# A change to a kernel

A Trainium2 kernel in Tile. Each change is traced through the code before it is run; then its result is given, and at the end why.

## The inputs

From the reference program:

~~~python
D_MODEL = 2048
BATCH = 1
SEQ = 256
DEPTH = 2
N_HEADS = 8
HEAD_DIM = 128
ATTN_W = N_HEADS * HEAD_DIM
CONV_CH = D_MODEL // 2
CONV_K = 31
FFN_HIDDEN = ((8 * D_MODEL // 3 + 255) // 256) * 256
PLE_DIM = 256
Q_BLOCK = 128
EPS = 1e-6
IN_COLS = 2 * CONV_CH + 3 * ATTN_W + N_HEADS + 2 * D_MODEL
NEG_INF = -1e30
kernel_name = "hybrid_conformer_fox_gated_trunk"
_drawn_inputs = setup_inputs
def setup_inputs(seed: int = 0) -> dict:
    key = jax.random.key(seed)
    ks = jax.random.split(key, 20)
    f32 = jnp.float32
    def w(k, shape, fan_in):
        return jax.random.normal(k, shape, f32) * (fan_in ** -0.5)
    def gain(k, shape):
        return 1.0 + 0.02 * jax.random.normal(k, shape, f32)
    return {
        "x": jax.random.normal(ks[0], (BATCH, SEQ, D_MODEL), f32),
        "p": jax.random.normal(ks[1], (DEPTH, BATCH, SEQ, PLE_DIM), f32),
        "norm_mix_g": gain(ks[2], (DEPTH, D_MODEL)),
        "w_in": w(ks[3], (DEPTH, D_MODEL, IN_COLS), D_MODEL),
        "b_forget": 2.0 + 0.1 * jax.random.normal(ks[4], (DEPTH, N_HEADS), f32),
        "conv_w": w(ks[5], (DEPTH, CONV_K, CONV_CH), CONV_K),
        "conv_b": 0.02 * jax.random.normal(ks[6], (DEPTH, CONV_CH), f32),
        "conv_ln_g": gain(ks[7], (DEPTH, CONV_CH)),
        "conv_ln_b": 0.02 * jax.random.normal(ks[8], (DEPTH, CONV_CH), f32),
        "w_conv_out": w(ks[9], (DEPTH, CONV_CH, D_MODEL), CONV_CH),
        "w_attn_out": w(ks[10], (DEPTH, ATTN_W, D_MODEL), ATTN_W),
        "w_out": w(ks[11], (DEPTH, D_MODEL, D_MODEL), D_MODEL),
        "norm_ffn_g": gain(ks[12], (DEPTH, D_MODEL)),
        "w_gate_up": w(ks[13], (DEPTH, D_MODEL, 2 * FFN_HIDDEN), D_MODEL),
        "w_down": w(ks[14], (DEPTH, FFN_HIDDEN, D_MODEL), FFN_HIDDEN),
        "norm_ple_g": gain(ks[15], (DEPTH, D_MODEL)),
        "w_ple_gate": w(ks[16], (DEPTH, D_MODEL, D_MODEL), D_MODEL),
        "w_ple_proj": w(ks[17], (DEPTH, PLE_DIM, D_MODEL), PLE_DIM),
        "final_g": gain(ks[18], (D_MODEL,)),
    }
def setup_inputs(seed=0):
    import zlib
    import numpy as np
    out = dict(_drawn_inputs(seed))
    spreads = {}
    factors = {'norm_mix_g': 4.308,
     'b_forget': 3.949,
     'conv_b': 3.081,
     'conv_ln_g': 5.787,
     'conv_ln_b': 6.8,
     'norm_ffn_g': 3.315,
     'norm_ple_g': 8.0,
     'final_g': 2.844}
    for name, (base, spread) in spreads.items():
        noise = np.random.default_rng([zlib.crc32(name.encode()), seed]).standard_normal(out[name].shape)
        drawn = base * np.exp(spread * noise) if base else spread * noise
        out[name] = __import__('jax').numpy.asarray(drawn.astype(out[name].dtype))
    for name, factor in factors.items():
        out[name] = (out[name] * factor).astype(out[name].dtype)
    return out
~~~

## The kernel

This version passes the check below.

~~~python
import math
from collections import deque
from contextlib import ExitStack
import concourse.bass as bass
import concourse.tile as tile
from concourse import mybir
from concourse._compat import with_exitstack
from concourse.masks import make_identity
F32 = mybir.dt.float32
F32R = mybir.dt.float32r
AF = mybir.ActivationFunctionType
ALU = mybir.AluOpType
AX = mybir.AxisListType
P = 128
D = 2048
S = 256
L = 2
H = 8
HD = 128
CH = 1024
CK = 31
FF = 5632
EPS = 1e-6
NEG = -1e30
KD = D // P
KC = CH // P
N4 = D // 512
NV = 3 * KD + KC * CK + 3 * KC
FFN_PARTS = (3, 4, 4)
PAIRS = 28
WARM = 10
RAWS = 8
FAST = (2, 1)
CONV = 7
PAUSE = 2 * CONV, lambda: None
GLU, VALUE, KEY, QUERY, GATE_A, GATE_B = (0, 2), (4, 5), (6, 8), (7, 9), 10, 14
@with_exitstack
def trunk(ctx, tc, xT, xR, pT, wI, wF, wC, wA, wOut, wGU, wD, wPG, wPP, vec, bF, gF, out):
    nc = tc.nc
    pool = lambda name, bufs, **kw: ctx.enter_context(tc.tile_pool(name=name, bufs=bufs, **kw))
    const = pool("const", 1)
    pairs = pool("pairs", PAIRS)
    raws = pool("raws", RAWS)
    whs = pool("whs", 5)
    wls = pool("wls", 5)
    tmps = pool("tmps", 4)
    keep = pool("keep", 2)
    pmm = pool("pmm", 2, space=bass.MemoryType.PSUM)
    pms = pool("pms", 4, space=bass.MemoryType.PSUM)
    act, dve, pe = nc.scalar, nc.vector, nc.tensor
    uid = iter(range(1 << 30))
    def pair(dtype=F32):
        return pairs.tile([P, 2, 512], dtype, tag="pair", name=f"pair{next(uid)}")
    def tmp():
        return tmps.tile([P, 512], F32, tag="tmp", name=f"tmp{next(uid)}")
    def small(n=2):
        return keep.tile([P, 16], F32, tag="small", name=f"small{next(uid)}", bufs=8)[:, :n]
    def bank_mm():
        return pmm.tile([P, 2, 512], F32, tag="mm", name=f"mm{next(uid)}")
    def bank_ms():
        return pms.tile([P, 512], F32, tag="ms", name=f"ms{next(uid)}")
    turns = deque()
    tasks = deque()
    background = deque()
    credit = [0]
    def run():
        for _ in range(len(turns)):
            turns.popleft()()
        if tasks:
            tasks.popleft()()
    def fill(n):
        credit[0] += n
        while background and credit[0] > 0:
            cost, op = background.popleft()
            credit[0] -= cost
            op()
        if not background:
            credit[0] = 0
    xt = const.tile([P, 2, D], F32, tag="xt", name="xt")
    vecs = const.tile([P, L * NV], F32, tag="vecs", name="vecs")
    bfs = const.tile([P, L, H], F32, tag="bfs", name="bfs")
    ident = const.tile([P, P], F32, tag="ident", name="ident")
    make_identity(nc, ident)
    ones = const.tile([P, P], F32, tag="ones", name="ones")
    nc.gpsimd.memset(ones, 1.0)
    inv_c = const.tile([P, 1], F32, tag="inv_c", name="inv_c")
    nc.gpsimd.memset(inv_c, 1.0 / CH)
    mean_c = const.tile([P, P], F32, tag="mean_c", name="mean_c")
    nc.gpsimd.memset(mean_c, 1.0 / CH)
    mhalf = const.tile([P, 2], F32, tag="mhalf", name="mhalf")
    nc.gpsimd.memset(mhalf, -0.5)
    upper = const.tile([P, S], F32, tag="upper", name="upper")
    nc.gpsimd.memset(upper, 1.0)
    nc.gpsimd.affine_select(
        out=upper[:, :P], in_=upper[:, :P], compare_op=ALU.is_ge, fill=0.0, base=0,
        pattern=[[1, P]], channel_multiplier=-1,
    )
    cmask = const.tile([P, S], F32, tag="cmask", name="cmask")
    nc.gpsimd.memset(cmask, 0.0)
    nc.gpsimd.affine_select(
        out=cmask[:, P:], in_=cmask[:, P:], compare_op=ALU.is_ge, fill=NEG, base=0,
        pattern=[[-1, P]], channel_multiplier=1,
    )
    nident = const.tile([P, P], F32R, tag="nident", name="nident")
    lf = const.tile([P, 2, P], F32, tag="lf", name="lf")
    nc.gpsimd.memset(lf, 0.0)
    def fetch(src):
        raw = raws.tile([P, 2, 512], F32, tag="raw", name=f"raw{next(uid)}")
        nc.sync.dma_start(raw.rearrange("p k n -> p (k n)"), src)
        return raw
    def split(raw):
        h = whs.tile([P, 2, 512], F32R, tag="wh", name=f"wh{next(uid)}")
        l = wls.tile([P, 2, 512], F32R, tag="wl", name=f"wl{next(uid)}")
        act.activation(h, raw, AF.Copy)
        dve.tensor_tensor(l, raw, h.bitcast(F32), op=ALU.subtract)
        recent[0] = h
        return h, l
    recent = [None]
    def fetch_first(src, hook):
        parts = []
        for half in range(2):
            raw = raws.tile([P, 2, 512], F32, tag="raw", name=f"raw{next(uid)}")
            h = whs.tile([P, 2, 512], F32R, tag="wh", name=f"wh{next(uid)}")
            l = wls.tile([P, 2, 512], F32R, tag="wl", name=f"wl{next(uid)}")
            c = half * 1024
            if half == 0:
                for k in range(2):
                    nc.scalar.dma_start(raw[:, k, :], src[:, k * 512 : (k + 1) * 512])
                warm()
                hook()
            else:
                nc.sync.dma_start(raw.rearrange("p k n -> p (k n)"), src[:, c : c + 1024])
            for k in range(2):
                act.activation(h[:, k, :], raw[:, k, :], AF.Copy)
                dve.tensor_tensor(l[:, k, :], raw[:, k, :], h[:, k, :].bitcast(F32), op=ALU.subtract)
            parts.append((h, l))
        return parts
    class Sum:
        def __init__(self, n, bank):
            self.n, self.left, self.bank = n, n, bank
        @property
        def t(self):
            return self.bank()
        def add(self, xh, xl, wh, wl):
            start = self.left == self.n
            self.left -= 1
            pe.matmul(self.t, lhsT=xh, rhs=wh, start=start, stop=False)
            pe.matmul(self.t, lhsT=xh, rhs=wl, start=False, stop=False)
            pe.matmul(self.t, lhsT=xl, rhs=wh, start=False, stop=self.left == 0)
    def once(make):
        made = []
        def get():
            if not made:
                made.append(make())
            return made[0]
        return get
    def sums_of_blocks(n1, n2=None):
        t = once(bank_mm)
        return t, Sum(n1, lambda: t()[:, 0, :]), Sum(n1 if n2 is None else n2, lambda: t()[:, 1, :])
    def plain(sums, xs, k0, parts, blocks=range(2)):
        h, l = parts
        for kk in range(2):
            for b in blocks:
                xh, xl = xs[k0 + kk]
                sums[b].add(xh(b), xl(b), h[:, kk, :], l[:, kk, :])
    def await_x(xs, ks):
        while not all(k in xs for k in ks):
            assert turns or tasks
            run()
    def chunk(groups, xs, hook=None):
        n = sum(len(ks) for _, ks in groups)
        if n == 2:
            sums = [Sum(n, once(bank_ms)) for _ in range(2)]
        else:
            t, *sums = sums_of_blocks(n)
        for src, ks in groups:
            if hook is not None:
                parts = fetch_first(src, hook)
                hook = None
            else:
                parts = [split(fetch(src[:, o * 512 : (o + 2) * 512])) for o in range(0, len(ks), 2)]
            await_x(xs, ks)
            for j, p in enumerate(parts):
                plain(sums, xs, ks[2 * j], p)
            run()
            fill(CONV)
        return t() if n > 2 else [b.t for b in sums]
    def fast_chunks(fast, w1, w2, xs, ks, first, by_block=None):
        nf, nk = 2 * len(fast), 4 * len(ks)
        p1, q5, q6, q7 = (Sum(nf, once(bank_ms)) for _ in range(4))
        c1, c11, c12 = sums_of_blocks(nf + nk)
        c2, c21, c22 = sums_of_blocks(nf + nk, nk)
        left = deque()
        for w, sums in ((w1, (c11, c12)), (w2, (c21, c22))):
            for g, k0 in enumerate(ks):
                for half in range(2):
                    left.append((w[len(fast) + g][:, half * 1024 : (half + 1) * 1024], sums, k0 + 2 * half))
        state = dict(quiet=True)
        def go(n=1):
            for _ in range(n):
                src, sums, k0 = left.popleft()
                parts = split(fetch(src))
                await_x(xs, (k0, k0 + 1))
                plain(sums, xs, k0, parts)
                fill(CONV // 2 + len(left) % 2)
                if not state["quiet"]:
                    run()
        def product(to, operand, raw):
            h, l = split(raw)
            xh, xl = operand
            for kk in range(2):
                to.add(xh(kk), xl(kk), h[:, kk, :], l[:, kk, :])
        add = lambda o, a, b: dve.tensor_tensor(o, a, b, op=ALU.add)
        sub = lambda o, a, b: dve.tensor_tensor(o, a, b, op=ALU.subtract)
        u1, u2 = pair(), pair()
        for g, f in enumerate(fast):
            a11, sm = fetch(w1[g][:, :1024]), fetch(w2[g][:, :1024])
            nc.gpsimd.dma_start(sm.rearrange("p k n -> p (k n)"), w1[g][:, :1024], accum_op=ALU.add)
            a22, a12 = fetch(w2[g][:, 1024:]), fetch(w1[g][:, 1024:])
            product(p1, f(B11), a11)
            product(c21, f(N4X), a22)
            go()
            product(c11, f(B21), a12)
            if len(left) > 2 * len(ks):
                go()
            product(q7, f(T3), sm)
            add(sm, sm, a22)
            product(q6, f(T2), sm)
            sub(a11, sm, a11)
            product(q5, f(M1), a11)
            add(a12, a12, sm)
            product(c12, f(B22), a12)
        act.activation(u1[:, 0, :], p1.t, AF.Copy)
        sub(u1[:, 1, :], u1[:, 0, :], q6.t)
        add(u2[:, 0, :], u1[:, 1, :], q7.t)
        add(u1[:, 1, :], u1[:, 1, :], q5.t)
        add(u2[:, 1, :], u2[:, 0, :], q5.t)
        state["quiet"] = False
        go(len(left) - 2 * len(ks))
        add(u1, u1, c1())
        first(u1)
        if by_block is None:
            go(len(left))
            sub(u2, c2(), u2)
            return u2
        go(len(left) - 4)
        held = [(split(fetch(src)), k0) for src, _, k0 in left]
        for b, c in enumerate((c21, c22)):
            for parts, k0 in held:
                plain([c, c], xs, k0, parts, [b])
            sub(u2[:, b, :], c.t, u2[:, b, :])
            by_block(b, u2)
    def by_four(w, n=N4):
        return [(w[g], range(4 * g, 4 * g + 4)) for g in range(n)]
    def halves(o, src, scale=None):
        hi, lo = o[..., :S], o[..., S:]
        if scale is None:
            act.activation(hi, src, AF.Copy)
            dve.tensor_tensor(lo, src, hi.bitcast(F32), op=ALU.subtract)
        else:
            act.activation(hi, src, AF.Copy, scale=scale)
            dve.scalar_tensor_tensor(lo, src, scale, hi.bitcast(F32), op0=ALU.mult, op1=ALU.subtract)
    def turned(src):
        for half in range(2):
            pt = bank_ms()
            for kk in range(2):
                for b in range(2):
                    c = (2 * half + kk) * P
                    pe.transpose(pt[:, kk * S + b * P : kk * S + (b + 1) * P], src(b)[:, c : c + P], ident)
            yield half, pt.rearrange("p (k s) -> p k s", k=2)
    def by_blocks(o):
        return (lambda b: o[:, b * P : (b + 1) * P]), (lambda b: o[:, S + b * P : S + (b + 1) * P])
    B11, B12, B21, B22, M1, T2, T3, N4X = range(8)
    class Fast:
        def __init__(self):
            self.f = [pair().rearrange("p a (n k s) -> p (a n) k s", n=2, k=2) for _ in range(2)]
        def take(self, half, pt, gains=None):
            src = pt.rearrange("p k (b s) -> p b k s", b=2)
            to = self.f[0][:, 2 * half : 2 * half + 2]
            if gains is None:
                act.activation(to, src, AF.Copy)
            else:
                for kk in range(2):
                    act.activation(to[:, :, kk, :], src[:, :, kk, :], AF.Copy, scale=gains[kk])
            if half == 1:
                self.make()
        def make(self):
            f = lambda n: self.f[n // 4][:, n % 4]
            sub = lambda o, a, b, op: dve.tensor_tensor(f(o), f(a), f(b), op=op)
            sub(M1, B11, B12, ALU.subtract)
            sub(T2, M1, B22, ALU.add)
            sub(T3, B22, B12, ALU.subtract)
            sub(N4X, B21, T2, ALU.subtract)
            self.h, self.l = [], []
            for t in self.f:
                h, l = (pair(F32R).rearrange("p a b -> p (a b)") for _ in range(2))
                t = t.rearrange("p n k s -> p (n k s)")
                act.activation(h, t, AF.Copy)
                dve.tensor_tensor(l, t, h.bitcast(F32), op=ALU.subtract)
                self.h.append(h.rearrange("p (n k s) -> p n k s", n=4, k=2))
                self.l.append(l.rearrange("p (n k s) -> p n k s", n=4, k=2))
            self.f = None
        def __call__(self, which):
            h, l = self.h[which // 4][:, which % 4], self.l[which // 4][:, which % 4]
            return (lambda kk: h[:, kk, :]), (lambda kk: l[:, kk, :])
        def column_tiles(self):
            for k in range(4):
                j, kk = divmod(k, 2)
                yield (
                    lambda b, j=j, kk=kk: self.h[0][:, 2 * j + b, kk, :],
                    lambda b, j=j, kk=kk: self.l[0][:, 2 * j + b, kk, :],
                )
        def both(self):
            for k in range(4):
                j, kk = divmod(k, 2)
                yield self.h[0][:, 2 * j : 2 * j + 2, kk, :], self.l[0][:, 2 * j : 2 * j + 2, kk, :]
    def operand(xs, k0, src, fast=None):
        for half, pt in turned(src):
            if fast is not None:
                fast.take(half, pt)
                continue
            o = pair(F32R)
            halves(o, pt)
            for kk in range(2):
                xs[k0 + 2 * half + kk] = by_blocks(o[:, kk, :])
        if fast is not None:
            xs.update(zip(range(k0, k0 + 4), fast.column_tiles()))
    class Norm:
        def __init__(self, gcol, fast=0):
            self.gcol, self.xs, self.tiles = gcol, {}, {}
            self.fast = [Fast() for _ in range(fast)]
            self.ss = small(8)
        def gain(self, k):
            return vecs[:, self.gcol + k : self.gcol + k + 1]
        def squares(self, n, blocks=range(2)):
            for b in blocks:
                act.activation(
                    tmp(), xt[:, b, n * 512 : (n + 1) * 512], AF.Square,
                    accum_out=self.ss[:, b * 4 + n : b * 4 + n + 1],
                )
        def turn(self, n):
            for half, pt in turned(lambda b: xt[:, b, n * 512 : (n + 1) * 512]):
                if n < len(self.fast):
                    self.fast[n].take(half, pt, [self.gain(4 * n + 2 * half + kk) for kk in range(2)])
                    if half == 1:
                        self.xs.update(zip(range(4 * n, 4 * n + 4), self.fast[n].column_tiles()))
                    continue
                o = pair(F32R)
                for kk in range(2):
                    k = 4 * n + 2 * half + kk
                    halves(o[:, kk, :], pt[:, kk, :], self.gain(k))
                    self.tiles[k] = o[:, kk, :]
                    self.xs[k] = by_blocks(self.tiles[k])
        def finish(self, blocks=2, b=0):
            if b == 0:
                self.rt = keep.tile([P, 2], F32, tag="rt", name=f"rt{next(uid)}", bufs=3)
            ms = small(blocks)
            ss = self.ss[:, 4 * b : 4 * (b + blocks)]
            dve.tensor_reduce(ms, ss.rearrange("p (b n) -> p b n", b=blocks), axis=AX.X, op=ALU.add)
            dve.tensor_scalar(ms, ms, 1.0 / D, EPS, op0=ALU.mult, op1=ALU.add)
            nc.gpsimd.tensor_tensor(self.rt[:, b : b + blocks], ms, mhalf[:, :blocks], op=ALU.pow)
        def r(self, b):
            return self.rt[:, b : b + 1]
    def advance(norm, n):
        norm.squares(n)
        turns.append(lambda: norm.turn(n))
        if n == N4 - 1:
            norm.finish()
    def rstd_c(q):
        ps = [bank_ms() for _ in range(2)]
        ms = small()
        for b in range(2):
            pe.matmul(ps[b][:, :1], lhsT=q[:, b * P : (b + 1) * P], rhs=inv_c, start=True, stop=True)
        for b in range(2):
            dve.tensor_scalar(ms[:, b : b + 1], ps[b][:, :1], EPS, None, op0=ALU.add)
        rt = small()
        nc.gpsimd.tensor_tensor(rt, ms, mhalf, op=ALU.pow)
        ps2 = bank_ms()
        dg = tmp()
        dve.tensor_scalar(dg[:, :P], ident, rt[:, 0:1], None, op0=ALU.mult)
        act.activation(dg[:, P:S], ident, AF.Copy, scale=rt[:, 1:2])
        pe.matmul(ps2[:, :S], lhsT=ones, rhs=dg[:, :S], start=True, stop=True)
        rb = keep.tile([P, S], F32, tag="lsum", name=f"rb{next(uid)}", bufs=1)
        act.activation(rb, ps2[:, :S], AF.Copy)
        return rb
    norm = Norm(0)
    xin = [pair() for _ in range(4)]
    def load_x(q, lo=0, hi=4):
        nc.sync.dma_start(
            xin[q].rearrange("p a b -> p (a b)")[:, lo * S : hi * S],
            xT[:, 4 * q + lo : 4 * q + hi, :].rearrange("p k s -> p (k s)"),
        )
    def take(q, lo=0, hi=4):
        for k in range(lo, hi):
            if k % 2 == 0:
                o = pair(F32R)
                norm.tiles[4 * q + k], norm.tiles[4 * q + k + 1] = o[:, 0, :], o[:, 1, :]
            norm.xs[4 * q + k] = by_blocks(norm.tiles[4 * q + k])
            halves(
                norm.tiles[4 * q + k], xin[q].rearrange("p a b -> p (a b)")[:, k * S : (k + 1) * S],
                norm.gain(4 * q + k),
            )
    load_x(0, 0, 2)
    nc.sync.dma_start(vecs[:, :KD], vec[:, :KD])
    def warm():
        act.activation(small(), ones[:, :2], AF.Copy)
        t = bank_ms()
        for _ in range(WARM):
            pe.matmul(t[:, :P], lhsT=ones, rhs=ones, start=True, stop=True)
    def hook():
        load_x(0, 2, 4)
        take(0)
    def early():
        norm.fast = [Fast()]
        for j in range(2):
            norm.fast[0].take(
                j, xin[0][:, j, :].rearrange("p (k s) -> p k s", k=2), [norm.gain(2 * j + kk) for kk in range(2)]
            )
        norm.xs.update(enumerate(norm.fast[0].column_tiles()))
    def rest(q):
        def go():
            take(q)
            load_x(q + 1) if q < 3 else None
            turns.append(rest(q + 1) if q < 3 else lambda: late(0))
        return go
    def late(b):
        if b < 2:
            act.activation(xt[:, b, :1], recent[0][:, 0, :1], AF.Copy)
            nc.sync.dma_start(xt[:, b, :], xR[:, b, :])
            turns.append(lambda: late(b + 1))
            return
        nc.sync.dma_start(vecs[:, KD:], vec[:, KD:])
        nc.sync.dma_start(bfs, bF.rearrange("l h -> (l h)").partition_broadcast(P))
        for n in range(N4):
            norm.squares(n)
        norm.finish()
        turns.append(early)
    for i in range(L):
        base = i * NV
        g_ffn, g_ple, c_w = base + KD, base + 2 * KD, base + 3 * KD
        c_b = c_w + KC * CK
        c_lg, c_lb = c_b + KC, c_b + 2 * KC
        col = lambda n: vecs[:, n : n + 1]
        def project(c, hook=None):
            return chunk(by_four(wI[i, c]), norm.xs, hook)
        u, cv = [], []
        def conv_ops(cs):
            for j in range(CK):
                for c in cs:
                    def op(c=c, j=j):
                        w = col(c_w + c * CK + j)
                        if j == 0:
                            dve.tensor_scalar(
                                cv[c], u[c][:, :S], w, col(c_b + c), op0=ALU.mult, op1=ALU.add
                            )
                        else:
                            dve.scalar_tensor_tensor(
                                cv[c], u[c][:, j : j + S], w, cv[c], op0=ALU.mult, op1=ALU.add,
                            )
                    yield 1, op
        def conv_in(hh, us):
            for half, pt in turned(lambda b: us[:, b, :]):
                for kk in range(2):
                    c = len(u)
                    uc = pairs.tile([P, 2, 512], F32, tag="pair", name=f"pair{next(uid)}") if c % 3 == 0 else None
                    if uc is not None:
                        conv_in.tile = uc.rearrange("p a b -> p (a b)")
                    uc = conv_in.tile[:, (c % 3) * 320 : (c % 3) * 320 + CK - 1 + S]
                    nc.gpsimd.memset(uc[:, : CK - 1], 0.0)
                    act.activation(uc[:, CK - 1 :], pt[:, kk, :], AF.Copy)
                    u.append(uc)
                    if c % 4 == 0:
                        conv_in.out = pair()
                    cv.append(conv_in.out[:, (c % 4) // 2, (c % 2) * S : (c % 2 + 1) * S])
                c = len(u)
                background.extend(conv_ops([c - 2, c - 1]))
        for hh in range(2):
            first = i == 0 and hh == 0
            if first:
                turns.append(lambda: (load_x(1), turns.append(rest(1))))
            pa = project(GLU[hh], hook if first else None)
            at, gt = pair(), pair()
            act.activation(at, pa, AF.Copy)
            pg = project(GLU[hh] + 1)
            for b in range(2):
                act.activation(gt[:, b, :], pg[:, b, :], AF.Sigmoid, scale=norm.r(b))
                dve.scalar_tensor_tensor(
                    at[:, b, :], at[:, b, :], norm.r(b), gt[:, b, :], op0=ALU.mult, op1=ALU.mult
                )
            turns.append(lambda hh=hh, at=at: conv_in(hh, at))
        wf = tmps.tile([P, KD, H], F32, tag="tmp", name=f"wf{next(uid)}")
        nc.sync.dma_start(wf, wF[i].rearrange("p (k h) -> p k h", h=H))
        wfc = tmps.tile([P, KD, 2, H], F32R, tag="tmp", name=f"wfc{next(uid)}")
        act.activation(wfc[:, :, 0, :], wf, AF.Copy)
        dve.tensor_tensor(wfc[:, :, 1, :], wf, wfc[:, :, 0, :].bitcast(F32), op=ALU.subtract)
        fls = tmp()
        chs = keep.tile([P, 512], F32R, tag="chs", name=f"chs{next(uid)}", bufs=1)
        ct = keep.tile([P, 16], F32, tag="ct", name=f"ct{next(uid)}", bufs=1)
        def logits():
            pf = bank_ms()
            lhsT = lambda k: wfc[:, k].rearrange("p a h -> p (a h)")
            for k in range(4, KD):
                pe.matmul(pf[:16, :], lhsT=lhsT(k), rhs=norm.tiles[k], start=(k == 4), stop=False)
            for k, (hi, lo) in enumerate(norm.fast[0].both()):
                pe.matmul(pf[:16, :S], lhsT=lhsT(k), rhs=hi, start=False, stop=False)
                pe.matmul(pf[:16, S:], lhsT=lhsT(k), rhs=lo, start=False, stop=(k == 3))
            act.activation(fls[:16, :], pf[:16, :], AF.Copy)
        def log_forget():
            pf = bank_ms()
            for b in range(2):
                for n in range(2):
                    c = b * 32 + n * 16
                    pe.transpose(
                        pf[:, c : c + 16], fls[:16, n * S + b * P : n * S + (b + 1) * P], ident[:16, :16]
                    )
            fl = small(16)
            dve.tensor_reduce(
                fl.rearrange("p (b h) -> p b h", h=H),
                pf[:, :64].rearrange("p (b m h) -> p b h m", b=2, h=H), axis=AX.X, op=ALU.add,
            )
            for b in range(2):
                dve.scalar_tensor_tensor(
                    fl[:, b * H : (b + 1) * H], fl[:, b * H : (b + 1) * H], norm.r(b), bfs[:, i, :],
                    op0=ALU.mult, op1=ALU.add,
                )
            ab = small(16)
            dve.tensor_scalar(ab, fl, -1.0, None, op0=ALU.mult)
            dve.tensor_tensor(ab, ab, fl, op=ALU.min)
            e = small(16)
            act.activation(e, ab, AF.Exp)
            z = small(16)
            dve.tensor_scalar(z, e, 2.0, None, op0=ALU.add)
            dve.reciprocal(z, z)
            dve.tensor_tensor(z, z, e, op=ALU.mult)
            z2 = small(16)
            dve.tensor_tensor(z2, z, z, op=ALU.mult)
            s = small(16)
            dve.tensor_scalar(s, z2, 1.0 / 17, 1.0 / 15, op0=ALU.mult, op1=ALU.add)
            for m in range(13, 0, -2):
                dve.tensor_tensor(s, s, z2, op=ALU.mult)
                dve.tensor_scalar(s, s, 1.0 / m, None, op0=ALU.add)
            dve.tensor_tensor(s, s, z, op=ALU.mult)
            dve.tensor_scalar(fl, fl, 0.0, None, op0=ALU.min)
            for b in range(2):
                sl = slice(b * H, (b + 1) * H)
                dve.scalar_tensor_tensor(lf[:, b, :H], s[:, sl], -2.0, fl[:, sl], op0=ALU.mult, op1=ALU.add)
        def running_sums():
            pc = bank_ms()
            pe.matmul(pc[:, :S], lhsT=lf[:, 0, :], rhs=upper, start=True, stop=False)
            pe.matmul(pc[:, P:S], lhsT=lf[:, 1, :], rhs=upper[:, :P], start=False, stop=True)
            halves(chs, pc[:, :S])
            pt0 = bank_ms()
            pe.matmul(pt0[:, :H], lhsT=upper[:, :P], rhs=lf[:, 0, :H], start=True, stop=True)
            act.activation(ct[:, :H], pt0[:, :H], AF.Copy)
            pt1 = bank_ms()
            pe.matmul(pt1[:, :H], lhsT=upper[:, P:], rhs=lf[:, 0, :H], start=True, stop=False)
            pe.matmul(pt1[:, :H], lhsT=upper[:, :P], rhs=lf[:, 1, :H], start=False, stop=True)
            act.activation(ct[:, H:], pt1[:, :H], AF.Copy)
        tasks.extend([logits, log_forget, lambda: None, running_sums])
        v = []
        for gq in range(2):
            pv_ = project(VALUE[gq])
            t = pair()
            for b in range(2):
                act.activation(t[:, b, :], pv_[:, b, :], AF.Copy, scale=norm.r(b))
            v.append(t)
        if i == 0:
            act.activation(nident, ident, AF.Copy, scale=-1.0)
        rq = keep.tile([P, 2], F32, tag="rq", name=f"rq{next(uid)}", bufs=1)
        dve.tensor_scalar(rq, norm.rt, 1.0 / math.sqrt(HD), None, op0=ALU.mult)
        kT, qT = {}, {}
        o_att = {}
        o_pairs = {}
        def by_column(c, to, h0, r):
            pp = project(c)
            t = pair()
            for b in range(2):
                act.activation(t[:, b, :], pp[:, b, :], AF.Copy, scale=r[:, b : b + 1])
            def turn():
                for half, pt in turned(lambda b: t[:, b, :]):
                    if half == 0:
                        turn.o = pair()
                    act.activation(turn.o[:, half, :], pt.rearrange("p k s -> p (k s)"), AF.Copy)
                    for kk in range(2):
                        to[h0 + 2 * half + kk] = turn.o[:, half, kk * S : (kk + 1) * S]
            turns.append(turn)
        def scores(hd):
            st = {}
            def sc():
                q, kt = qT[hd], kT[hd]
                st["p"] = tmp()
                for b in range(2):
                    n = (b + 1) * P
                    ps = bank_ms()
                    pe.matmul(ps[:, :n], lhsT=q[:, b * P : n], rhs=kt[:, :n], start=True, stop=False)
                    row = nident[:, hd : hd + 1].to_broadcast([P, P])
                    pe.matmul(ps[:, :n], lhsT=row, rhs=chs[:, S : S + n], start=False, stop=False)
                    pe.matmul(ps[:, :n], lhsT=row, rhs=chs[:, :n], start=False, stop=True)
                    t = st["p"][:, b * P : b * P + n]
                    dve.scalar_tensor_tensor(
                        t, ps[:, :n], ct[:, b * H + hd : b * H + hd + 1],
                        cmask[:, S - n :], op0=ALU.add, op1=ALU.add,
                    )
                    nm = small(3)
                    dve.tensor_reduce(nm[:, 0:1], t, axis=AX.X, op=ALU.max, negate=True)
                    act.activation(t, t, AF.Exp, bias=nm[:, 0:1], accum_out=nm[:, 1:2])
                    dve.reciprocal(nm[:, 2:3], nm[:, 1:2])
                    dve.tensor_scalar(t, t, nm[:, 2:3], None, op0=ALU.mult)
            def tr():
                pr = st["p"]
                pt = bank_ms()
                for n in range(3):
                    pe.transpose(pt[:, n * P : (n + 1) * P], pr[:, n * P : (n + 1) * P], ident)
                tt = tmp()
                act.activation(tt[:, : S + P], pt[:, : S + P], AF.Copy)
                st["t"] = tt
            def pv():
                tt = st["t"]
                po = bank_ms()
                vh = v[hd // 4]
                hs = slice((hd % 4) * HD, (hd % 4 + 1) * HD)
                pe.matmul(po[:, :S], lhsT=vh[:, 0, hs], rhs=tt[:, :S], start=True, stop=False)
                pe.matmul(po[:, P:S], lhsT=vh[:, 1, hs], rhs=tt[:, S : S + P], start=False, stop=True)
                if hd % 2 == 0:
                    o_pairs[hd // 2] = pair(F32R)
                o = o_pairs[hd // 2][:, hd % 2, :]
                halves(o, po[:, :S])
                o_att[hd] = by_blocks(o)
            return sc, tr, pv
        def attend(h0):
            heads = [scores(h0 + n) for n in range(4)]
            for n in range(4 + 2):
                if n >= 2:
                    tasks.append(heads[n - 2][2])
                if 1 <= n <= 4:
                    tasks.append(heads[n - 1][1])
                if n < 4:
                    tasks.append(heads[n][0])
        for hh in range(2):
            by_column(KEY[hh], kT, 4 * hh, norm.rt)
            by_column(QUERY[hh], qT, 4 * hh, rq)
            turns.append(lambda hh=hh: attend(4 * hh))
        o_conv = {}
        def conv_norm():
            sm = tmp()
            yield 1, lambda: dve.tensor_tensor(sm[:, :S], cv[0], cv[1], op=ALU.add)
            for c in range(2, KC):
                yield 1, lambda c=c: dve.tensor_tensor(sm[:, :S], sm[:, :S], cv[c], op=ALU.add)
            yield PAUSE
            ps = bank_ms()
            sq = keep.tile([P, S], F32, tag="lsum", name=f"lsum{next(uid)}", bufs=1)
            def center(c):
                if c == 0:
                    pe.matmul(ps[:, :S], lhsT=mean_c, rhs=sm[:, :S], start=True, stop=True)
                dve.scalar_tensor_tensor(cv[c], ps[:, :S], -1.0, cv[c], op0=ALU.mult, op1=ALU.add)
                if c == 0:
                    act.activation(sq, cv[c], AF.Square)
                else:
                    t = tmp()[:, :S]
                    act.activation(t, cv[c], AF.Square)
                    dve.tensor_tensor(sq, sq, t, op=ALU.add)
            for c in range(KC):
                yield 2, lambda c=c: center(c)
            r = {}
            def stat():
                r["rb"] = rstd_c(sq)
            yield PAUSE
            yield 6, stat
            def finish(c):
                t = cv[c]
                dve.tensor_tensor(t, t, r["rb"], op=ALU.mult)
                z = tmp()[:, :S]
                act.activation(z, t, AF.Sigmoid, scale=col(c_lg + c), bias=col(c_lb + c))
                dve.tensor_scalar(t, t, col(c_lg + c), col(c_lb + c), op0=ALU.mult, op1=ALU.add)
                dve.tensor_tensor(t, t, z, op=ALU.mult)
                if c % 2 == 0:
                    r["o"] = pair(F32R)
                o = r["o"][:, c % 2, :]
                halves(o, t)
                o_conv[c] = by_blocks(o)
            for c in range(KC):
                yield 4, lambda c=c: finish(c)
        def lazy(gen):
            it = gen()
            def step():
                f = next(it, None)
                if f is not None:
                    credit[0] -= f[0]
                    f[1]()
                    background.appendleft((0, step))
            return 0, step
        background.append(lazy(conv_norm))
        def sigmoids(c):
            ts = []
            def gate(t):
                for b in range(2):
                    act.activation(t[:, b, :], t[:, b, :], AF.Sigmoid, scale=norm.r(b))
                ts.append(t)
            gate(fast_chunks(norm.fast, wI[i, c], wI[i, c + 1], norm.xs, (4, 8, 12), gate))
            return ts
        def gated_by(t, pp):
            dve.tensor_tensor(t, t, pp, op=ALU.mult)
        y_att = sigmoids(GATE_B) + sigmoids(GATE_B + 2)
        while tasks:
            run()
        for n in range(N4):
            gated_by(y_att[n], chunk(by_four(wA[i, n], 2), o_att))
        merged = {}
        fast_merged = Fast()
        for n in range(N4):
            if n % 2 == 0:
                gate_a = sigmoids(GATE_A + n)
            if n == 0:
                while background:
                    fill(9)
            t = gate_a[n % 2]
            gated_by(t, chunk(by_four(wC[i, n], 2), o_conv))
            dve.tensor_tensor(t, t, y_att[n], op=ALU.add)
            turns.append(
                lambda n=n, t=t: operand(merged, 4 * n, lambda b: t[:, b, :], fast_merged if n == 0 else None)
            )
        def residual(n, acc):
            xc = xt[:, :, n * 512 : (n + 1) * 512]
            dve.tensor_tensor(xc, xc, acc, op=ALU.add)
        norm = Norm(g_ffn, fast=max(FAST))
        def onto_x(norm, n):
            def go(y):
                residual(n, y)
                if norm is not None:
                    advance(norm, n)
            return go
        for n in range(0, N4, 2):
            onto_x(norm, n + 1)(
                fast_chunks([fast_merged], wOut[i, n], wOut[i, n + 1], merged, (4, 8, 12), onto_x(norm, n))
            )
        after = Norm(g_ple, fast=1)
        c0 = 0
        for part, nch in enumerate(FFN_PARTS):
            hid = {}
            fast_hid = Fast()
            for c in range(c0, c0 + nch):
                w1, w2 = wGU[i, 2 * c], wGU[i, 2 * c + 1]
                o = pair() if c == 0 else None
                def gate(g):
                    nonlocal o
                    if o is None:
                        o = g
                    for b in range(2):
                        act.activation(o[:, b, :], g[:, b, :], AF.Silu, scale=norm.r(b))
                if c == 0:
                    gate(chunk(by_four(w1), norm.xs))
                    up = chunk(by_four(w2), norm.xs)
                else:
                    nf = FAST[c % len(FAST)]
                    up = fast_chunks(norm.fast[:nf], w1, w2, norm.xs, range(4 * nf, KD, 4), gate)
                for b in range(2):
                    dve.scalar_tensor_tensor(
                        o[:, b, :], up[:, b, :], norm.r(b), o[:, b, :], op0=ALU.mult, op1=ALU.mult
                    )
                turns.append(
                    lambda c=c, o=o, hid=hid, fast=fast_hid if c == c0 else None:
                    operand(hid, 4 * c, lambda b: o[:, b, :], fast)
                )
            for n in range(0, N4, 2):
                await_x(hid, (4 * c0,))
                on = after if part == len(FFN_PARTS) - 1 else None
                onto_x(on, n + 1)(
                    fast_chunks(
                        [fast_hid], wD[i, n][c0 : c0 + nch], wD[i, n + 1][c0 : c0 + nch], hid,
                        range(4 * c0 + 4, 4 * c0 + 4 * nch, 4), onto_x(on, n),
                    )
                )
            c0 += nch
            if part == len(FFN_PARTS) - 2:
                pin = tmp().rearrange("p (k s) -> p k s", k=2)
                nc.sync.dma_start(pin, pT[i])
                po = pair(F32R)
                halves(po, pin)
                ps = {k: by_blocks(po[:, k, :]) for k in range(2)}
        norm = after
        last = i == L - 1
        if last:
            gb = [pair().rearrange("p a b -> p (a b)") for _ in range(2)]
            for n in range(2):
                nc.sync.dma_start(gb[n], gF[n * 1024 : (n + 1) * 1024].partition_broadcast(P))
        after = Norm(0 if last else (i + 1) * NV, fast=int(not last))
        e = []
        def embed(n, y, blocks):
            xc = xt[:, blocks, n * 512 : (n + 1) * 512]
            for b in range(2)[blocks]:
                act.activation(y[:, b, :], y[:, b, :], AF.Sigmoid, scale=norm.r(b))
            y = y[:, blocks, :]
            dve.tensor_tensor(y, y, e[n][:, blocks, :], op=ALU.mult)
            dve.tensor_tensor(xc, xc, y, op=ALU.add)
            for b in range(2)[blocks]:
                if last:
                    after.squares(n, [b])
                    if n == N4 - 1:
                        after.finish(1, b)
                    xb = xt[:, b, n * 512 : (n + 1) * 512]
                    dve.tensor_tensor(xb, xb, gb[n // 2][:, (n % 2) * 512 : (n % 2 + 1) * 512], op=ALU.mult)
        def embedded(n):
            def go(y):
                embed(n, y, slice(0, 2))
                if not last:
                    advance(after, n)
            return go
        def end(b, y):
            embed(N4 - 1, y, slice(b, b + 1))
            for o in range(0, D, 512):
                xc = xt[:, b, o : o + 512]
                if o % 1024 == 0:
                    dve.tensor_scalar(xc, xc, after.r(b), None, op0=ALU.mult)
                    nc.sync.dma_start(out[:, b, o : o + 512], xc)
                else:
                    act.activation(xc, xc, AF.Copy, scale=after.r(b))
                    nc.scalar.dma_start(out[:, b, o : o + 512], xc)
        for n in range(0, N4, 2):
            for m in range(2):
                e.append(pair())
                for b, t in enumerate(chunk([(wPP[i, n + m], range(2))], ps)):
                    act.activation(e[n + m][:, b, :], t, AF.Copy)
            ending = last and n == N4 - 2
            y = fast_chunks(
                norm.fast, wPG[i, n], wPG[i, n + 1], norm.xs, (4, 8, 12), embedded(n),
                by_block=end if ending else None,
            )
            if not ending:
                embedded(n + 1)(y)
        norm = after
def kernel(**inputs):
    import numpy as np
    import concourse.bacc as bacc
    from concourse.bass_utils import run_bass_kernel_spmd
    a = {k: np.asarray(v) for k, v in inputs.items()}
    def chunks(w):
        kk, n = w.shape
        return w.reshape(kk // 512, 4, P, n // 512, 512).transpose(3, 0, 2, 1, 4).reshape(n // 512, kk // 512, P, 2048)
    def cols(v):
        return v.reshape(-1, P).T
    wI, wF, wC, wA, wOut, wGU, wD, wPG, wPP, vec = ([] for _ in range(10))
    for i in range(L):
        w = a["w_in"][i]
        c = lambda lo: chunks(w[:, lo : lo + 512])[0]
        wI.append(np.stack(
            [c(lo) for lo in (0, 1024, 512, 1536, 4096, 4608, 3072, 2048, 3584, 2560)]
            + [c(5128 + 512 * n) for n in range(8)]
        ))
        wF.append(w[:, 5120:5128].reshape(KD, P, H).transpose(1, 0, 2).reshape(P, KD * H))
        wC.append(chunks(a["w_conv_out"][i]))
        wA.append(chunks(a["w_attn_out"][i]))
        wOut.append(chunks(a["w_out"][i]))
        gu = chunks(a["w_gate_up"][i])
        wGU.append(np.stack([gu[: FF // 512], gu[FF // 512 :]], 1).reshape(gu.shape))
        wD.append(chunks(a["w_down"][i]))
        wPG.append(chunks(a["w_ple_gate"][i]))
        wPP.append(a["w_ple_proj"][i].reshape(2, P, N4, 512).transpose(2, 1, 0, 3).reshape(N4, P, 1024))
        vec += [cols(a["norm_mix_g"][i]), cols(a["norm_ffn_g"][i]), cols(a["norm_ple_g"][i])]
        vec.append(a["conv_w"][i].reshape(CK, KC, P).transpose(2, 1, 0).reshape(P, KC * CK))
        vec += [cols(a["conv_b"][i]), cols(a["conv_ln_g"][i]), cols(a["conv_ln_b"][i])]
    x = a["x"].reshape(S, D)
    arrays = {
        "xT": x.reshape(S, KD, P).transpose(2, 1, 0),
        "xR": x.reshape(2, P, D).transpose(1, 0, 2),
        "pT": a["p"].reshape(L, S, 2, P).transpose(0, 3, 2, 1),
        "wI": np.stack(wI), "wF": np.stack(wF), "wC": np.stack(wC), "wA": np.stack(wA),
        "wOut": np.stack(wOut), "wGU": np.stack(wGU), "wD": np.stack(wD),
        "wPG": np.stack(wPG), "wPP": np.stack(wPP),
        "vec": np.concatenate(vec, 1), "bF": a["b_forget"], "gF": a["final_g"],
    }
    arrays = {f"in_{k}_dram": np.ascontiguousarray(v) for k, v in arrays.items()}
    nc = bacc.Bacc("TRN2", target_bir_lowering=False, num_devices=1, dynamic_dma_scratch_size=4096)
    args = [
        nc.dram_tensor(k, v.shape, mybir.dt.from_np(v.dtype), kind="ExternalInput").ap()
        for k, v in arrays.items()
    ]
    args.append(nc.dram_tensor("out_0_dram", (P, 2, D), F32, kind="ExternalOutput").ap())
    with tile.TileContext(nc) as tc:
        trunk(tc, *args)
    r = run_bass_kernel_spmd(nc, [arrays], core_ids=[0])
    got = r.results[0]["out_0_dram"]
    return np.ascontiguousarray(got.transpose(1, 0, 2).reshape(1, S, D))
~~~

## The check

Each version is built for the chip and then run in the instruction-level simulator with its race detector on. The run must end, and the outputs must be finite and agree with the reference within bounds. A version can fail by a data race, a semaphore race, a deadlock, NaN or inf, wrong values, a read of memory that it has not written, or a refusal by the build. The simulator fills memory that was never written with NaN and refuses most reads of bytes that still belong to an earlier tile. Tile gives a tile its slot at its first write; tiles of one tag take their slots in the order in which the code first writes them, while other ready work may be reordered; a deadlock over slots is found when the kernel is built.

## Change 1, to the kernel above

~~~diff
--- before.py
+++ after.py
@@ -273,9 +273,11 @@
     B11, B12, B21, B22, M1, T2, T3, N4X = range(8)
     class Fast:
         def __init__(self):
-            self.f = [pair().rearrange("p a (n k s) -> p (a n) k s", n=2, k=2) for _ in range(2)]
+            self.f = None
         def take(self, half, pt, gains=None):
             src = pt.rearrange("p k (b s) -> p b k s", b=2)
+            if half == 0:
+                self.f = [pair().rearrange("p a (n k s) -> p (a n) k s", n=2, k=2) for _ in range(2)]
             to = self.f[0][:, 2 * half : 2 * half + 2]
             if gains is None:
                 act.activation(to, src, AF.Copy)
@@ -411,12 +413,14 @@
         load_x(0, 2, 4)
         take(0)
     def early():
-        norm.fast = [Fast()]
-        for j in range(2):
-            norm.fast[0].take(
-                j, xin[0][:, j, :].rearrange("p (k s) -> p k s", k=2), [norm.gain(2 * j + kk) for kk in range(2)]
-            )
-        norm.xs.update(enumerate(norm.fast[0].column_tiles()))
+        norm.fast = [Fast() for _ in range(2)]
+        for q, f in enumerate(norm.fast):
+            for j in range(2):
+                f.take(
+                    j, xin[q][:, j, :].rearrange("p (k s) -> p k s", k=2),
+                    [norm.gain(4 * q + 2 * j + kk) for kk in range(2)],
+                )
+            norm.xs.update(zip(range(4 * q, 4 * q + 4), f.column_tiles()))
     def rest(q):
         def go():
             take(q)
@@ -499,11 +503,11 @@
         def logits():
             pf = bank_ms()
             lhsT = lambda k: wfc[:, k].rearrange("p a h -> p (a h)")
-            for k in range(4, KD):
-                pe.matmul(pf[:16, :], lhsT=lhsT(k), rhs=norm.tiles[k], start=(k == 4), stop=False)
-            for k, (hi, lo) in enumerate(norm.fast[0].both()):
+            for k in range(8, KD):
+                pe.matmul(pf[:16, :], lhsT=lhsT(k), rhs=norm.tiles[k], start=(k == 8), stop=False)
+            for k, (hi, lo) in enumerate(part for f in norm.fast for part in f.both()):
                 pe.matmul(pf[:16, :S], lhsT=lhsT(k), rhs=hi, start=False, stop=False)
-                pe.matmul(pf[:16, S:], lhsT=lhsT(k), rhs=lo, start=False, stop=(k == 3))
+                pe.matmul(pf[:16, S:], lhsT=lhsT(k), rhs=lo, start=False, stop=(k == 7))
             act.activation(fls[:16, :], pf[:16, :], AF.Copy)
         def log_forget():
             pf = bank_ms()
@@ -690,26 +694,26 @@
                     background.appendleft((0, step))
             return 0, step
         background.append(lazy(conv_norm))
-        def sigmoids(c):
+        def sigmoids(c, nf):
             ts = []
             def gate(t):
                 for b in range(2):
                     act.activation(t[:, b, :], t[:, b, :], AF.Sigmoid, scale=norm.r(b))
                 ts.append(t)
-            gate(fast_chunks(norm.fast, wI[i, c], wI[i, c + 1], norm.xs, (4, 8, 12), gate))
+            gate(fast_chunks(norm.fast[:nf], wI[i, c], wI[i, c + 1], norm.xs, range(4 * nf, KD, 4), gate))
             return ts
         def gated_by(t, pp):
             dve.tensor_tensor(t, t, pp, op=ALU.mult)
-        y_att = sigmoids(GATE_B) + sigmoids(GATE_B + 2)
+        y_att = sigmoids(GATE_B, 1) + sigmoids(GATE_B + 2, 1)
         while tasks:
             run()
         for n in range(N4):
             gated_by(y_att[n], chunk(by_four(wA[i, n], 2), o_att))
         merged = {}
-        fast_merged = Fast()
+        fast_merged = [Fast() for _ in range(2)]
         for n in range(N4):
             if n % 2 == 0:
-                gate_a = sigmoids(GATE_A + n)
+                gate_a = sigmoids(GATE_A + n, 2)
             if n == 0:
                 while background:
                     fill(9)
@@ -717,7 +721,7 @@
             gated_by(t, chunk(by_four(wC[i, n], 2), o_conv))
             dve.tensor_tensor(t, t, y_att[n], op=ALU.add)
             turns.append(
-                lambda n=n, t=t: operand(merged, 4 * n, lambda b: t[:, b, :], fast_merged if n == 0 else None)
+                lambda n=n, t=t: operand(merged, 4 * n, lambda b: t[:, b, :], fast_merged[n] if n < 2 else None)
             )
         def residual(n, acc):
             xc = xt[:, :, n * 512 : (n + 1) * 512]
@@ -731,7 +735,7 @@
             return go
         for n in range(0, N4, 2):
             onto_x(norm, n + 1)(
-                fast_chunks([fast_merged], wOut[i, n], wOut[i, n + 1], merged, (4, 8, 12), onto_x(norm, n))
+                fast_chunks(fast_merged, wOut[i, n], wOut[i, n + 1], merged, (8, 12), onto_x(norm, n))
             )
         after = Norm(g_ple, fast=1)
         c0 = 0
@@ -783,7 +787,7 @@
             gb = [pair().rearrange("p a b -> p (a b)") for _ in range(2)]
             for n in range(2):
                 nc.sync.dma_start(gb[n], gF[n * 1024 : (n + 1) * 1024].partition_broadcast(P))
-        after = Norm(0 if last else (i + 1) * NV, fast=int(not last))
+        after = Norm(0 if last else (i + 1) * NV, fast=0 if last else 2)
         e = []
         def embed(n, y, blocks):
             xc = xt[:, blocks, n * 512 : (n + 1) * 512]
~~~

### Trace

1. The hunks in order.
- `Fast.__init__` and `take`: the two staging `pair()` calls move to `half == 0`; tag "pair".
- `early`: two `Fast` objects, from `xin[0]` and `xin[1]`; gains 0..7; `norm.xs[0..7]` replaced.
- `logits`: `norm.tiles[8..15]`, then eight `both()` parts; `start` at k=8, `stop` at k=7; bank `pf`.
- `sigmoids(c, nf)`: nf=1 for `GATE_B`, nf=2 for `GATE_A`; `ks = range(4*nf, 16, 4)`.
- `fast_merged`: two objects, for n=0 and n=1; `wOut` called with `ks=(8, 12)`.
- `after`: `fast=2` for layer 1's mix norm.

2. Lazy staging. `take` is called with half 0 before half 1 in `turned` and in `early`. `self.f[0]` is written by both halves and `self.f[1]` by `make`. A slot is given at first write, so moving the `pair()` call changes no lifetime.

3. `early`. Is `xin[1]` written first? `load_x(1)` runs in the first turn. The chain is rest(1), rest(2), rest(3), late(0), late(1), late(2), early, one per `run()`, and `await_x` adds runs. It finishes during the first two projections, before `VALUE`. `load_x` lays out `(k s)`, so `xin[q][:, j, :]` holds k-tiles 4q+2j and 4q+2j+1, matching `gain(4*q + 2*j + kk)`. Gains 0..7 come from `vecs[:, :KD]`. At `early` about 8 operand pairs, 2 `xin`, `at`/`gt`, 2 staging and 8 new pairs are live, under 28.

4. `logits`. The matmul at k=8 has `start=True` over `pf[:16, :]`, all 512 columns, so every later write accumulates. Parts k=0..7 come from `fast[0]` then `fast[1]` and pair with `lhsT(0..7)`. In layer 1, `turn(n)` for n=2,3 fills `tiles[8..15]`. `turn(3)` is queued by `advance` and runs in layer 1's first projection. All sixteen k are covered once.

5. `sigmoids`, nf=1: `range(4,16,4)` equals (4,8,12). `xs[4..7]` are now column tiles of `fast[1]`: `h[0][:, 2*j+b, kk, :]` is k-tile 2j+kk, token block b, 128 contiguous F32R columns, the operand `by_blocks` gave. With nf=2: nf*2=4, nk=8, `c11` expects 12 adds: 2 groups × 2 from B21 plus 8 plain. `left` holds 8. g=0: `go()` leaves 7, 7>4 leaves 6. g=1: 5, then 4. `go(0)`, `first`, `go(4)`. All four `w1` entries are consumed before `c1()` is read.

6. `wOut`. Are `fast_merged[0]` and `[1]` made before `f(B11)`? Turn n=0 runs in chunk n=1 of `wC`, turn n=1 inside `sigmoids(GATE_A + 2, 2)` once `quiet` is false, turn n=2 in chunk n=3. Turn n=3 is pending. `left` is w1:(8,10,12,14), w2:(8,10,12,14); the third `go()` calls `await_x(xs, (12, 13))`, which runs it. Weight groups are `w[0], w[1]` fast and `w[2+g]` plain, matching k 8 and 12.

7. Slots of tag "pair", `PAIRS = 28`. A `Fast` keeps four pairs after `make` (h and l of two tiles). A plain group of four k-tiles keeps two. `norm.xs[0..7]` are read to the last gate, and `h[1], l[1]` of both objects are read in `sigmoids(GATE_A + 2, 2)`. So the mix norm holds 4+4+4 = 12 pairs through the mixer; before it held 4+6 = 10.

8. Before attention. Conv inputs `u` take 3 pairs (c=0,3,6), `cv` 2, `v` 2, `kT`/`qT` 4, plus one `t` in transit.
Conv progress: 8×31 = 248 ops of cost 1. `fill(7)` is called four times per projection, 28 credits. Ops enter with `conv_in(0)` at the first run of projection 3. Projections 3 to 10 give 8×28 = 224, with the queue never empty: 124 ops are queued at projection 3, and 124 more at projection 5 after 56 are spent. After projection 10, 24 ops remain, all for c=6,7, in the third `u` pair. The first two `u` pairs (c=0..5, ops up to 186) are free by then.

9. Attention timing. `attend(0)` is queued after projection 8 and runs at the first run of projection 9, appending 12 tasks. Each run pops one, so eight are done through projection 10: sc0, tr0, sc1, pv0, tr1, sc2, pv1, tr2. Four remain: sc3, pv2, tr3, pv3. `attend(4)` adds 12 more. Each nf=1 `fast_chunks` has 12 `go` steps, 2 quiet, so 10 runs. Two calls give 20 runs for 16 tasks.

10. First `GATE_B` call, before any run. Live: norm 12, u 1, cv 2, v 2, K0 and Q0 (head 2,3 share one pair per four heads, sc3 pending) 2, K1 1, `t` of QUERY[1] 1, o_pairs[0] 1, u1/u2 2: 24. First run: Q1 +1, `t` freed, sc3 frees K0, Q0: 22. Then o_pairs[1] gives 23; u frees within about 7 steps. `conv_norm` costs 7+14+16+14+6+32 = 89 more credits; each call gives about 42.
Second call: norm 12, cv 2, v 2, K1/Q1 2, y_att 4, o_pairs up to 4 = 26 at most, K1/Q1 freed after sc7. After this call 84−24 = 60 credits are spent, so `finish` starts near its end: o_conv 1. Under 28.

11. `wA` chunks free o_att 4 at the end, while o_conv grows to 4: norm 12, y_att 4, o_att 4, cv 2, o_conv 4 = 26 at most.

12. `GATE_A` phase. n=0: norm 12, y_att 4, o_conv 4, gates 2 = 22. Chunk n=1 runs turn 0: y_att[0] freed (21), staging 2 and h/l; peak 21+2+2 = 25, then f[0] frees, 26 with h1/l1, settling at 24 after gate 0 frees. y_att[1] freed: 23.
n=2: u1, u2 written: 25. Turn 1 runs at the first non-quiet `go`, with three plain steps left. The B operands of both `Fast` objects (`h[1], l[1]`) are no longer read, and ks=(8,12) leave `h[0], l[0]` unread too: 8 pairs free. Turn 1 has ample room.

13. `wOut` and after: merged 4+4+2+2 = 12, u1/u2 2, FFN norm forming at most 12 plus 2 staging. In the second call, `turn(1)` of the FFN norm runs after the fast products, with merged fast freed. In the first call `turn(0)`: 12+2+6 = 20. PLE phase of layer 0: norm 10, po 1, e 4, u 2, `after` two objects 8 plus 2 staging = 27 at the very most; `turn(1)` runs during the `wPP` chunks of n=2, before u1/u2, at about 10+1+2+4+6 = 23.

14. Raw and PSUM use with nf=2 is four `ms` banks (p1, q5, q6, q7). Could a turn inside the quiet `await_x` need a fifth? In `wOut` n=0, turn 3 runs at the third `go()`, the first of g=1. By then g=0 has written q7, q6, q5 and p1, all four `pms` slots, and they are read only after the loop. Turn 3 calls `turned`, which writes `bank_ms()`. That fifth tile needs a slot. The slots are freed only after the g=1 products and `act.activation(u1[:, 0, :], p1.t, ...)`. Before the change the second quiet `go` needed k=6,7, present already.

15. Can the g=1 products proceed without the plain step? p1's g=1 product precedes `go()` in the code, so p1 completes, and its copy into u1 needs only p1 and a pair slot. Ready work may be reordered, and u1, u2 are first written after turn 3's `o` pairs in code order. Tiles of one tag are first written in code order: u1's first write follows `halves(o, pt)`, which needs `pt`, which needs an `ms` slot. Every reader of p1, q5, q6, q7 writes u1 or u2. The cycle closes: `pt` waits for a slot, slot release waits for u1, u1 waits for `o`, `o` waits for `pt`.

16. Weighing. Indices, accumulation counts and pair slots close. The "ms" cycle of steps 14 and 15 arises in layer 0's first `wOut` call on every schedule and should be found at build as a deadlock over slots.

Verdict before the run: it deadlocks (chance of passing: 5 in 100).

### Result

The version deadlocked.

~~~text
DeadlockException: Deadlock detected!
Tile ms860_4644 (needed by I-4645, InstMatmult from kernel.py::269) is waiting for a slot of tag 'ms' of pool 'pms' (bufs=4); all of that tag's slots are held by ms825_4498, ms840_4567, ms843_4579, ms846_4591.
Tile wh897_4838 (needed by I-4840, InstActivation from kernel.py::114) is waiting for a slot of tag 'wh' of pool 'whs' (bufs=5); all of that tag's slots are held by wh858_4640, wh864_4672, wh867_4684, wh875_4733, wh894_4820.
Tile raw934_4988 (needed by I-4989, InstDMACopy from kernel.py::109) is waiting for a slot of tag 'raw' of pool 'raws' (bufs=8); all of that tag's slots are held by raw896_4836, raw903_4862, raw904_4864, raw905_4867, raw906_4869, raw913_4893, raw919_4922, raw933_4986.
If the tiles on a line above must be live at the same time, raise bufs= for their tag or give some of them another tag.
  line 882, in kernel: with tile.TileContext(nc) as tc:
~~~

## Trying a fix

Steps 14 and 15 found it: `ms860_4644` is turn 3's `pt`, and the four holders, `ms825_4498` to `ms846_4591`, are q7, q6, q5 and p1. The `wh` and `raw` lines likely follow from that stall. The repair runs turn 3 before `fast_chunks` takes its banks.

~~~diff
--- before.py
+++ after.py
@@ -727,4 +727,5 @@
             xc = xt[:, :, n * 512 : (n + 1) * 512]
             dve.tensor_tensor(xc, xc, acc, op=ALU.add)
+        await_x(merged, (12, 13, 14, 15))
         norm = Norm(g_ffn, fast=max(FAST))
         def onto_x(norm, n):
~~~

Turn 3 now writes its `pt` and both `o` pairs before p1 and u1, so the third quiet `go()` finds k=12 and 13 and runs nothing. Pairs stay low there: merged 12, at most two gates and o_conv 4. The other calls with two `Fast` objects already have all their operands. The remaining risk is a later count that the deadlock hid, mainly layer 0's PLE phase with about 24 pairs and layer 1's mixer. Chance of passing: 87 in 100.

The patched version passed the check.

The run bears out the patch: with turn 3 run before the first `wOut` call the build ends, and the counts that the deadlock hid hold as well. The patched version was not run on a chip. It cures the fault for the check and keeps the whole change, giving up only the overlap of turn 3 with that call's fast products. "q7, q6, q5 and p1" is out of order: the code writes p1, q7, q6, q5.

## Why change 1 failed

The deciding rule comes from the check: tiles of one tag are first written in code order, in tag "pair" as in tag "ms". A turn that the code runs inside the quiet loop therefore stands ahead of `u1` and `u2`, whose writes are what frees the four banks.

In the original kernel's `wOut` calls the quiet steps needed only k0 = 4 and 6, which already existed, so the code ran no turn before the first writes of `u1` and `u2`.

On a chip. The build stops while the instructions are being ordered, so no program exists and nothing reaches a chip.

The trace in hindsight. Steps 14 and 15 decided it, by the real cause; step 6 had already placed turn 3 at the third `go()`.

Step 7 is false in "`norm.xs[0..7]` are read to the last gate". `sigmoids(GATE_A + n, 2)` uses `ks` 8 and 12, and `h[0], l[0]` stay live through `f(B11)`, `f(B21)` and `f(B22)`. The count of 12 stands.

Step 12 is false in "The B operands of both `Fast` objects (`h[1], l[1]`)". B11 to B22 are indices 0 to 3, in `h[0], l[0]`; `h[1], l[1]` hold M1, T2, T3 and N4X. The 8 freed pairs stand.

The message reports no wait for a "pair" slot. The later phases that step 13 counts were built and run in the patched version, and no wait for a slot deadlocked there. The trace named no second fault, and the run showed none.

To carry over. When a change alters what is awaited in a loop that holds every slot of a tag across its trips, here by more fast groups and other `ks`, list the operands each step in that loop awaits. Check that none is made by deferred work needing a slot of that tag before the holders' readers can run.
